# A change to a kernel

A Trainium2 kernel in Tile. Each change is traced through the code before it is run; then its result is given, and at the end why.

## The inputs

From the reference program:

~~~python
D_MODEL = 1024
BATCH = 1
SEQ = 256
DEPTH = 4
DEC_BATCH = 8
DEC_SEQ = 4
PAST_LEN = 1024
PAGE_SIZE = 128
N_MIXERS = 3
N_SWA = (DEPTH + 2) // 3
N_GDN = (DEPTH + 1) // 3
N_HGRN = DEPTH // 3
SWA_HEAD_DIM = 64
SWA_HEADS = D_MODEL // SWA_HEAD_DIM
SWA_KV_HEADS = SWA_HEADS // 4
SWA_GROUP = SWA_HEADS // SWA_KV_HEADS
WINDOW = 128
ROT_DIM = SWA_HEAD_DIM // 4
ROPE_THETA = 500000.0
SWA_IN = (SWA_HEADS + 2 * SWA_KV_HEADS) * SWA_HEAD_DIM
GDN_HEAD_DIM = 128
GDN_QK_HEADS = D_MODEL // GDN_HEAD_DIM
GDN_V_HEADS = 2 * GDN_QK_HEADS
GDN_KEY_DIM = GDN_QK_HEADS * GDN_HEAD_DIM
GDN_V_DIM = GDN_V_HEADS * GDN_HEAD_DIM
GDN_CONV_DIM = 2 * GDN_KEY_DIM + GDN_V_DIM
GDN_CONV = 4
GDN_CHUNK = 64
GDN_IN = GDN_CONV_DIM + GDN_V_DIM + 2 * GDN_V_HEADS
HG_HEAD_DIM = 128
HG_HEADS = D_MODEL // HG_HEAD_DIM
HG_DIM = HG_HEADS * HG_HEAD_DIM
HG_CHUNK = 32
D_FF = ((8 * D_MODEL // 3 + 127) // 128) * 128
NORM_EPS = 1e-6
NEG_INF = -1e30
~~~

The reference program's inputs, by name, type and shape:

~~~text
x_prompt: float32 [1, 256, 1024]
x_sample: float32 [8, 4, 1024]
cache_swa_k: float32 [2, 8, 128, 4, 64]
cache_swa_v: float32 [2, 8, 128, 4, 64]
state_gdn: float32 [1, 8, 16, 128, 128]
state_gdn_conv: float32 [1, 8, 3, 4096]
state_hgrn: float32 [1, 8, 8, 128, 128]
norm_ffn: float32 [4, 2, 1024]
ffn_w_in: float32 [4, 2, 1024, 5632]
ffn_w_out: float32 [4, 2, 2816, 1024]
norm_mix: float32 [4, 1024]
swa_w_in: float32 [2, 1024, 1536]
swa_w_out: float32 [2, 1024, 1024]
swa_sinks: float32 [2, 16]
gdn_w_in: float32 [1, 1024, 6176]
gdn_conv_w: float32 [1, 4, 4096]
gdn_a_log: float32 [1, 16]
gdn_dt_bias: float32 [1, 16]
gdn_norm: float32 [1, 128]
gdn_w_out: float32 [1, 2048, 1024]
hgrn_w_in: float32 [1, 1024, 4096]
hgrn_lb_logits: float32 [4, 1024]
hgrn_norm: float32 [1, 128]
hgrn_w_out: float32 [1, 1024, 1024]
final_norm: float32 [1024]
~~~

## The kernel

This version passes the check below. Parts that the changes do not touch are left out, as marked.

~~~python
from contextlib import ExitStack, contextmanager
from itertools import zip_longest
import concourse.bass as bass
import concourse.tile as tile
from concourse import mybir
from concourse._compat import with_exitstack
F32 = mybir.dt.float32
F32R = mybir.dt.float32r
I32 = mybir.dt.int32
AF = mybir.ActivationFunctionType
ALU = mybir.AluOpType
AX = mybir.AxisListType
# ... lines 13 to 18 left out
class Stream:
    def __init__(self, nc, raw, split, psum):
        self.nc, self.raw, self.split_pool, self.psum = nc, raw, split, psum
        self.chunks, self.jobs = [], []
        self.loaded, self.tiles, self.left = 0, {}, {}
# ... lines 24 to 27 left out
        self.held, self.mms, self.tags = [], [], {}
    def chunk(self, loads):
        self.chunks.append(loads)
        return len(self.chunks) - 1
    def job(self, chunk, view, nk, xs, acc, start, stop, evac=None, m=128):
# ... lines 33 to 37 left out
            t = self.raw.tile([128, 4, CW], F32, tag="raw", name="raw", bufs=RAW)
# ... lines 39 to 42 left out
    def split_to(self, upto):
        while self.nsplit < min(upto, len(self.jobs)):
            j = self.nsplit
            chunk, view, nk, m = *self.jobs[j][:3], self.jobs[j][8]
            self.load(chunk + 1)
            src = view(self.tiles[chunk])
            hi = self.split_pool.tile([128, 4, 128], F32R, tag="hi", name="hi", bufs=AHEAD + 1)
# ... lines 50 to 63 left out
        for evac, acc in self.held:
            evac(acc)
        self.held = []
    def run(self, count, hold=False):
        self.mms = []
        for j in range(self.njob, self.njob + count):
            self.split_to(j + 1 + AHEAD)
            chunk, view, nk, xs, acc, start, stop, evac, m = self.jobs[j]
            hi, lo = self.parts.pop(j)
            if start:
                self.accs[acc] = self.psum.tile([128, 512], F32, tag=self.tags.pop(acc, "acc"), name="acc")
# ... lines 75 to 89 left out
def trunk(ctx: ExitStack, tc: tile.TileContext, I, consts, O):
    nc = tc.nc
    V, S, G, PE = nc.vector, nc.scalar, nc.gpsimd, nc.tensor
    const = ctx.enter_context(tc.tile_pool(name="const", bufs=1))
    slab = ctx.enter_context(tc.tile_pool(name="slab", bufs=16))
    raw = ctx.enter_context(tc.tile_pool(name="raw", bufs=1))
    split = ctx.enter_context(tc.tile_pool(name="split", bufs=1))
    work = ctx.enter_context(tc.tile_pool(name="work", bufs=1))
    small = ctx.enter_context(tc.tile_pool(name="small", bufs=4))
    psum = ctx.enter_context(tc.tile_pool(name="psum", bufs=1, space=bass.MemoryType.PSUM))
# ... lines 100 to 103 left out
    st = Stream(nc, raw, split, Acc)
    def misc(tag="ma"):
        return Acc.tile([128, 512], F32, tag, tag)
# ... lines 107 to 109 left out
    def mx(cols, tag, bufs, name=None, dt=F32):
# ... lines 111 to 120 left out
    def sm(cols, tag, bufs=4):
# ... lines 122 to 131 left out
    ident = cc["ident"]
# ... lines 133 to 150 left out
    def w_in_group(w, c0, key, evacs, m=128):
# ... lines 152 to 163 left out
    def w_out_all(K, loads, srcs, key, evac, k0=0, end=None, mgs=range(4)):
# ... lines 165 to 215 left out
        for _ in range(3):
# ... lines 217 to 228 left out
        ps = misc()
        for c, c0 in enumerate((0, 128, 160)):
# ... lines 231 to 234 left out
        V.tensor_scalar(v, nrm[key]["ps"][:, 0:3], 1.0 / D, EPS, ALU.mult, ALU.add)
# ... lines 236 to 239 left out
        ps = misc()
        for c, (c0, n, i0) in enumerate(TOK):
            PE.matmul(ps[:, c0:c0 + n], r[:, c:c + 1].to_broadcast([128, 128]), ident[:, i0:i0 + n])
        rb = wk([128, T], "rbc")
        S.activation(out=rb, in_=ps[:, :T], func=AF.Copy)
# ... lines 245 to 251 left out
        ps, v = misc(), n["ssq"]
# ... lines 253 to 279 left out
        V.tensor_tensor(out=x[:, m], in0=x[:, m], in1=ps[:, :T], op=ALU.add)
# ... lines 281 to 296 left out
        for c0 in range(0, DFF, CW):
# ... lines 298 to 317 left out
    def swa(i, j):
        key = ("m", i)
        w = I["swa_w_in"][j]
        L = {}
# ... lines 322 to 326 left out
        def cache_unit(b):
# ... lines 328 to 331 left out
            for a in range(2):
                for gp in range(2):
                    PE.transpose(ps[:, (gp * 2 + a) * 128:(gp * 2 + a + 1) * 128],
                                 kc[:, a, gp * 128:(gp + 1) * 128], ident)
            S.activation(out=L["kT8"][:, :, b:b + 2, :], in_=ps.rearrange("p (g b j) -> p g b j", g=2, b=2),
                         func=AF.Copy)
        def tables():
            rb = nrm[key]["rbc"]
            for nm, eng, c in (("C", V, "rc"), ("S", V, "rs")):
                L[c] = mx(T, c, 1)
                eng.tensor_tensor(out=L[c], in0=cc[nm], in1=rb, op=ALU.mult)
            for c in ("rc", "rs"):
                L[c + "q"] = mx(T, c + "q", 1)
                S.activation(out=L[c + "q"], in_=L[c], func=AF.Copy, scale=-SWA_SCALE)
        swap = [(a ^ 8) if a < 16 else a for a in range(32)]
        def rope(dst, ps, q):
# ... lines 348 to 351 left out
            V.tensor_tensor(out=dst, in0=dst, in1=sh, op=ALU.add)
        def ev_kv(ps, m):
            if m == 0:
# ... lines 355 to 357 left out
                L["ktok"] = L["m4"][:, 512:768]
# ... lines 359 to 365 left out
        def ev_q(ps, m):
# ... lines 367 to 373 left out
            if m % 4 == 3:
                for hf in range(2):
                    sample_unit(m // 4, hf)
        def kv_tok_unit():
            kv = L["kv"]
            L["new"] = [mx(1024, "new", 2)[0:8].rearrange("p (a c f) -> p a c f", a=2, c=2)
                        for _ in range(2)]
            ps = misc()
            for c in range(2):
                for gp in range(2):
                    PE.transpose(ps[:, c * 256 + gp * 128:c * 256 + gp * 128 + 128],
                                 kv[:, 2 + gp, c * 128:(c + 1) * 128], ident)
            S.activation(out=L["m4"][:, 0:512], in_=ps, func=AF.Copy)
            ps = misc()
            for gp in range(2):
                PE.transpose(ps[:, gp * 128:gp * 128 + 128], kv[:, gp, 128:256], ident)
            S.activation(out=L["ktok"], in_=ps[:, :256], func=AF.Copy)
            for p in range(4):
                ps = misc()
                for a in range(4):
                    PE.transpose(ps[0:8, a * 128:(a + 1) * 128], kv[:, a, 256 + 8 * p:264 + 8 * p], ident)
                S.activation(out=L["new"][p // 2][:, p % 2], in_=ps[0:8].rearrange("t (a f) -> t a f", a=2), func=AF.Copy)
            nc.sync.dma_start(out=O[2][j, 0].rearrange("t g d -> t (g d)"), in_=L["ktok"])
            nc.sync.dma_start(out=O[3][j, 0].rearrange("t g d -> t (g d)"), in_=L["vtok"][:, 1])
            for a, o in ((0, O[7]), (1, O[8])):
# ... lines 399 to 403 left out
        def soft(ps, cuts, mask, sink):
            e, k = mx(384, "e", 6), len(cuts)
            m, r, es = sm(2, "m"), sm(2, "rs"), sm(2, "es")
            for c, (a, b) in enumerate(cuts):
                V.tensor_tensor_reduce(out=e[:, a:b], in0=ps[:, a:b], in1=mask[c], scale=1.0, scalar=sink[1],
                                       op0=ALU.add, op1=ALU.min, accum_out=m[:, c:c + 1])
            for c, (a, b) in enumerate(cuts):
                S.activation(out=e[:, a:b], in_=e[:, a:b], func=AF.Exp, bias=m[:, c:c + 1],
                             scale=-1.0, accum_out=r[:, c:c + 1])
            S.activation(out=es[:, :k], in_=m[:, :k], func=AF.Exp, bias=sink[0])
            V.tensor_tensor(out=r[:, :k], in0=r[:, :k], in1=es[:, :k], op=ALU.add)
            V.reciprocal(out=r[:, :k], in_=r[:, :k])
            for c, (a, b) in enumerate(cuts):
                V.tensor_scalar_mul(e[:, a:b], e[:, a:b], r[:, c:c + 1])
            return e
        def prompt_unit(gp, hg):
# ... lines 420 to 422 left out
            for c, n in ((0, 128), (128, 256)):
                for h, ps in zip(hs, ss):
                    PE.matmul(ps[:, c:c + n], q[h, tl, c:c + 128], kv[h, gp, 0:n])
            for par in range(2):
                c = j * 16 + 4 * (2 * gp + par) + hg
                es.append(soft(ss[par], ((0, 128), (128, 384)), (cc["maskp"][:, 128:256], cc["maskp"]), [t[:, c:c + 1] for t in sinks]))
            for par in range(2):
                ps = misc()
                for c in range(3):
                    PE.transpose(ps[:, c * 128:(c + 1) * 128], es[par][:, c * 128:(c + 1) * 128], ident)
                t = mx(384, "pt", 6)
                S.activation(out=t, in_=ps[:, :384], func=AF.Copy)
                pt.append(t)
            ps = misc("s")
            for o, a, c, start, stop in ((0, 0, 0, True, True), (128, 0, 128, True, False), (128, 1, 256, False, True)):
                for par, h in enumerate(hs):
# ... lines 439 to 441 left out
            S.activation(out=oh[:, tl, 0:256], in_=ps[:, 0:256], func=AF.Copy)
            V.tensor_tensor(out=ol[:, tl, 0:256], in0=ps[:, 0:256], in1=oh[:, tl, 0:256], op=ALU.subtract)
        def sample_unit(gp, hf):
            kv = L["kv"]
            ps = misc("c%d" % hf)
            cells = [(4 * gp // 2 + i // 2, 2 * hf + i % 2, slice(32 * i, 32 * i + 32)) for i in range(4)]
# ... lines 448 to 454 left out
            for c, n in enumerate((128, 128, 8)):
                PE.transpose(ps[0:n, c * 128:(c + 1) * 128], e[:, c * 128:c * 128 + n], ident)
            t = mx(384, "pt", 6)
            S.activation(out=t[:, 0:256], in_=ps[:, 0:256], func=AF.Copy)
            S.activation(out=t[0:8, 256:384], in_=ps[0:8, 256:384], func=AF.Copy)
# ... lines 460 to 467 left out
            oh, ol = (t[:, :, 256 + 16 * hf:272 + 16 * hf].rearrange("p a (q c) -> p a q c", q=2) for t in L["o"][gp])
            src = ps[:, 0:64].rearrange("p (q a c) -> p a q c", q=2, a=4)
            S.activation(out=oh, in_=src, func=AF.Copy)
            V.tensor_tensor(out=ol, in0=src, in1=oh, op=ALU.subtract)
        def loads(k0, nk, cols):
            r = []
            for par in range(2):
                h = slice(64 * par, 64 * par + 64)
                a = (2 * k0 + 4 * par) * 64
                src = I["swa_w_out"][j][a:a + 256, cols].rearrange("(k p) c -> p k c", p=64)
                r.append(((lambda t, h=h: t[h]), src))
            return r
        def out(evac, k0, end, mgs=range(4)):
            w_out_all(8, loads, lambda k: tuple((lambda e=e: L["o"][k // 4][e][:, k % 4]) for e in range(2)), key,
                      evac, k0, end, mgs)
        def q_jobs(m0):
            for kc in range(2):
                loads = []
                for a in range(2):
                    c0 = (m0 // 4) * 512 + a * 256 + (m0 % 4) * 64
                    src = w[kc * 512:(kc + 1) * 512, c0:c0 + 128].rearrange("(k p) c -> p k c", p=128)
                    loads.append(((lambda t, a=a: t[:, :, a * 128:a * 128 + 128]), src))
                c = st.chunk(loads)
# ... lines 491 to 509 left out
    def gdn(i, j):
        key = ("m", i)
        w = I["gdn_w_in"][j]
        L = {"st": {}, "vs": {}, "vt": {}, "u": {}}
        KQ, z = {}, Slabs(F32)
        oh, ol = Slabs(F32R), Slabs(F32R)
        NV, NW = 16, [12]
        DC = 3
        SP = 6000
        QP, QM = 6000, 4
        ZE = 2
        ZM = 4
        KS = 8
        QG = 6500
        CP, VP, RP = 0, 3000, 0
        def flat(t):
            return t.rearrange("p a t -> p (a t)")
        def px(cols, tag, bufs, name=None, dt=F32):
            return M[1].tile([128, cols], dt, tag=tag, name=name or tag, bufs=bufs)
        def cw_tile(name):
            return px(1024, "cw", 4, name)
        def hs(name):
            return px(256, "sh", 4, name)
        def kq(kh):
            if kh // 2 not in KQ:
                KQ[kh // 2] = flat(half())
            return KQ[kh // 2][:, kh % 2 * 576:kh % 2 * 576 + 576]
        def part(kh, isq):
            t = kq(kh)
            v = t[:, 0:512].rearrange("p (c a s) -> p c a s", c=2, a=4)
            return v[:, :, 1:3] if isq else v[:, :, 0:4:3], t[:, 544:576] if isq else t[:, 512:544]
        def chunk(kh, n, isq):
            c, e = divmod(n, 2)
            at = c * 256 + (64 + e * 64 if isq else e * 192)
            return kq(kh)[:, at:at + 64]
        def as_part(t):
            return t.rearrange("p (c e s) -> p c e s", c=2, e=2)
        def history():
            L["hist"] = flat(half())[:, 0:768].rearrange("p (a e r) -> p a e r", a=8, e=4)
            t = px(1024, "cs", 1)[0:96]
            for e in range(4):
                nc.sync.dma_start(out=t[24 * e:24 * e + 24], in_=I["state_gdn_conv"][j][:, :, e * 1024:e * 1024 + 1024].rearrange("b t c -> (b t) c"))
            for hf in range(2):
                ps = misc()
                for a in range(4):
                    PE.transpose(ps[:, a * 96:a * 96 + 96], t[:, hf * 512 + a * 128:hf * 512 + a * 128 + 128], ident[0:96, 0:96])
                S.activation(out=L["hist"][:, 4 * hf:4 * hf + 4], in_=ps[:, 0:384].rearrange("p (a e r) -> p a e r", a=4, e=4), func=AF.Copy)
        def conv(ps, mt, dst):
            rb = nrm[key]["rbc"]
            n, e = divmod(mt, 4)
            b = px(384, "w", NW[0], "buf")
# ... lines 561 to 566 left out
            a = px(384, "w", NW[0], "acc")
            S.activation(out=a[:, 0:312], in_=b[:, 0:312], func=AF.Identity, scale=cw[:, mt:mt + 1])
            for t in range(1, 4):
                V.scalar_tensor_tensor(out=a[:, 0:312], in0=b[:, t:t + 312], scalar=cw[:, 32 * t + mt:32 * t + mt + 1],
                                       in1=a[:, 0:312], op0=ALU.mult, op1=ALU.add)
# ... lines 572 to 579 left out
            if e == 0:
                L["co"] = mx(108, "co", 2).rearrange("p (r e) -> p r e", e=4)
            G.tensor_copy(out=L["co"][:, 0:3, e], in_=b[:, 256:259])
            G.tensor_copy(out=L["co"][:, 3:27, e].rearrange("p (b s) -> p b s", s=3), in_=bs[:, :, 4:7])
            if e == 3:
                ps = misc()
                PE.transpose(ps[0:108, 0:128], L["co"].rearrange("p r e -> p (r e)"), ident)
                t = px(384, "w", NW[0], "cso")[0:108, 0:128]
                S.activation(out=t, in_=ps[0:108, 0:128], func=AF.Copy)
                cols = slice(mt * 128 - 384, mt * 128 + 128)
                for o, a, b in ((O[5][j, 0], 0, 12), (O[10][j].rearrange("b t c -> (b t) c"), 12, 108)):
                    nc.sync.dma_start(out=o[:, cols].rearrange("r (e c) -> r e c", e=4), in_=t[a:b])
        def sq_unit(a, nm):
            if "smalls" not in L:
                L["smalls"] = mx(200, "smalls", 1)
                L["ssk"], L["eq"], L["irk"] = (L["smalls"][:, c:c + 40] for c in (0, 40, 80))
            ps = misc()
            for m in range(4):
                t, ts = part(4 * a + m, nm == "q")
                sq = px(384, "w", NW[0], "sq")
# ... lines 600 to 602 left out
            ss = px(384, "w", NW[0], "ss")[0:4, 0:T]
            if nm == "q":
# ... lines 605 to 611 left out
            for n in range(4):
                for h in (0, 64):
                    PE.matmul(ps[h:h + 64, n:16:4], ss[:, n * 64:n * 64 + 64], ident[0:4, 0:4])
            for h in range(0, 128, 32):
                PE.matmul(ps[h:h + 32, 16:20], ss[:, 256:T], ident[0:4, 0:4])
            cols = slice(a * 20, a * 20 + 20)
            if nm == "q":
                V.tensor_scalar(L["eq"][:, cols], ps[:, 0:20], 128 * EPS, 128 * EPS * EPS, ALU.mult, ALU.add)
            else:
                V.tensor_scalar(L["ssk"][:, cols], ps[:, 0:20], 1.0, EPS, ALU.mult, ALU.add)
            if a and nm == "k":
# ... lines 623 to 625 left out
                L["c"], L["cdec"] = L["c"][:, 0:48], L["c"][:, 48:96]
# ... lines 627 to 629 left out
                V.tensor_tensor(out=L["cdec"], in0=L["c"], in1=L["dec"], op=ALU.mult)
# ... lines 631 to 638 left out
        def ev_gates(ps, m):
            t = wk([128, T], "ba")
            r4 = px(384, "w", NW[0], "ba4")[:, 0:128]
# ... lines 642 to 647 left out
        def gates_unit(t, r4):
            ps = misc()
            for n in range(4):
                for e in range(2):
                    PE.matmul(ps[64 * e:64 * e + 64, n:64:4], t[:, n * 64:n * 64 + 64], ident[96:128, 96 + e:128:2])
            PE.transpose(ps[:, 64:96], r4, ident[96:128, 96:128])
            gt = mx(288, "gt", 1)
            beta, g, xa, e, u, d = (gt[:, a * 48:a * 48 + 48] for a in range(6))
            for a, b, c in ((0, 32, 0), (32, 48, 64)):
                n = b - a
                S.activation(out=beta[:, a:b], in_=ps[:, c:c + n], func=AF.Exp, scale=-1.0)
                V.tensor_tensor(out=xa[:, a:b], in0=ps[:, c + n:c + 2 * n], in1=dtb[:, a:b], op=ALU.add)
            V.tensor_scalar_add(beta, beta, 1.0)
            V.reciprocal(out=beta, in_=beta)
            V.scalar_tensor_tensor(out=e, in0=xa, scalar=-1.0, in1=xa, op0=ALU.mult, op1=ALU.max)
            S.activation(out=e, in_=e, func=AF.Exp, scale=-1.0)
# ... lines 664 to 669 left out
            V.tensor_tensor(out=g, in0=g, in1=d, op=ALU.add)
            V.scalar_tensor_tensor(out=g, in0=xa, scalar=0.0, in1=g, op0=ALU.max, op1=ALU.add)
            V.tensor_tensor(out=g, in0=g, in1=nea, op=ALU.mult)
            L["beta"], L["g"], L["nP"], L["c"] = beta, g, xa, mx(96, "cd", 1)
        def cumsums():
            g, gs = L["g"][:, 0:32], L["g"][0:32, 32:48]
            gm = px(384, "w", NW[0], "gm")[:, 0:128][0:32]
# ... lines 677 to 688 left out
            L["P"], L["dec"] = ex[:, 0:48], ex[:, 48:96]
            L["egl"] = ex[:, 96:160].rearrange("p (r x) -> p r x", r=2)
            L["Pq"] = ex[:, 288:304]
            L["egs"] = ex[:, 160:288].rearrange("p (b h) -> p b h", b=8)
            V.tensor_scalar_mul(L["nP"], L["P"], -1.0)
# ... lines 694 to 716 left out
        def gram_unit(kh, isq):
            nm, nms, at = ("at", "qks", 256) if isq else ("A", "kks", 0)
            if kh % 4 == 0:
                L[nm, kh // 4] = flat(half())[:, 0:1024].rearrange("p (x i) -> p x i", i=64)
            if kh == 0:
                if not isq:
# ... lines 723 to 735 left out
        def decays():
            L["E"] = M[1].tile([128, 2048], F32, tag="E", name="E", bufs=1).rearrange("p (x i) -> p x i", i=64)
            u2 = cc["u2"].unsqueeze(1).to_broadcast([128, 8, 64])
            banks = []
# ... lines 740 to 766 left out
        def sample_decays():
            A, E = L["iv"] = iv()
# ... lines 769 to 772 left out
        def sample_inverse_unit():
            B, E = L["iv"]
            A, IA = iv()
# ... lines 776 to 788 left out
            ps = small(lambda o, h: PE.transpose(o, B[:, h], ident[0:32, 0:32]))
            S.activation(out=A, in_=ps, func=AF.Copy)
            V.tensor_tensor(out=IA, in0=id3, in1=A, op=ALU.subtract)
            ps = small(lambda o, h: PE.matmul(o, A[:, h], B[:, h]))
            V.tensor_tensor(out=B, in0=ps, in1=id3, op=ALU.add)
            ps = small(lambda o, h: PE.matmul(o, IA[:, h], B[:, h]))
            S.activation(out=A, in_=ps, func=AF.Copy)
            ps = misc("s")
            PE.matmul(ps, cc["rep"][0:32], A.rearrange("p h i -> p (h i)"))
            S.activation(out=L["ts"].rearrange("p h i -> p (h i)"), in_=ps, func=AF.Copy)
        def solve_tiles():
            L["sv"] = A, X, tmp, xc = [px(1024, "sv", 4, nm) for nm in ("A", "X", "tmp", "xc")]
            G.memset(X, 0.0)
            G.memset(X[:, 0:1024:33], 1.0)
        def solve_unit():
            AD, XD, YD = (dram.tile([128, 1024], F32, name=nm) for nm in ("AD", "XD", "YD"))
            def blocks(t, qd):
                return t.rearrange("(x q) (j i) -> q j x i", q=4, j=32)[qd]
            for hh in range(2):
                for qd in range(4):
                    o = 32 * (qd % 2)
                    nc.sync.dma_start(out=blocks(AD, qd)[:, 16 * hh:16 * hh + 16],
                                      in_=L["A", hh][32 * qd:32 * qd + 32, :, o:o + 32])
            A, X, tmp, xc = L["sv"]
            nc.sync.dma_start(out=A, in_=AD)
            A3, X3 = (t.rearrange("p (j i) -> p j i", j=32) for t in (A, X))
            t3 = tmp.rearrange("p (j i) -> p j i", j=32)
            for a in range(31):
                m = a + 1
                cuts = [m, (m + 33) // 2, 32] if m < 30 else [m, 32]
                parts = [(i0, i1, tmp[:, i0 * 32:i0 * 32 + (i1 - i0) * m].rearrange("p (i j) -> p i j", j=m))
                         for i0, i1 in zip(cuts, cuts[1:])]
# ... lines 821 to 829 left out
            for hf in range(2):
                nc.sync.dma_start(out=xc[64 * hf:64 * hf + 32], in_=blocks(XD, 2 * hf))
            for hh in range(2):
                for qd in range(4):
                    o = 32 * (qd % 2)
                    nc.sync.dma_start(out=L["A", hh][32 * qd:32 * qd + 32, :, o:o + 32],
                                      in_=blocks(YD, qd)[:, 16 * hh:16 * hh + 16])
        def merge_unit():
            tmp, xc = L["sv"][2], L["xc"]
            for hh in range(2):
                A, p0, p1, t1 = L["A", hh], misc("c0"), misc("c1"), tmp[:, hh * 512:hh * 512 + 512]
                cells = [(x, slice(x * 32, x * 32 + 32), slice(64 * hf, 64 * hf + 32), slice(64 * hf + 32, 64 * hf + 64))
                         for x in range(16) for hf in range(2)]
                for x, cl, a, b in cells:
                    PE.matmul(p0[b, cl], A[a, x, 32:64], xc[a, 16 * hh + x])
                V.tensor_copy(out=t1[32:64], in_=p0[32:64])
                S.activation(out=t1[96:128], in_=p0[96:128], func=AF.Copy)
                for x, cl, a, b in cells:
                    PE.matmul(p1[a, cl], t1[b, cl], A[b, x, 32:64])
                for a in (0, 64):
                    S.activation(out=A[a:a + 32, :, 32:64], in_=p1[a:a + 32].rearrange("p (x i) -> p x i", x=16),
                                 func=AF.Copy, scale=-1.0)
        def ev_v(ps, m):
            if m % 2 == 0:
                L["v"] = px(768, "v", 2)
# ... lines 855 to 872 left out
        def four(t):
            t4 = hs("four")[:, 0:128]
            S.activation(out=t4.rearrange("p (r t) -> p r t", r=4), in_=t.unsqueeze(1).to_broadcast([128, 4, 32]), func=AF.Copy)
            return t4
        def v_unit(kh, t):
            if kh % 2 == 0:
                L["vt"][kh // 2] = (px(1024, "vt", 3) if kh < 6 else flat(half())[:, 0:1024]).rearrange("p (h n v) -> p h n v", h=2, n=4)
            vs = L["vs"][kh] = px(256, "vs", 3)
            cols, scol = at_chunk(kh)
            ps, p2 = misc(), misc()
            for n in range(4):
                PE.transpose(ps[:, n * 128:n * 128 + 128], t[:, n * 128:n * 128 + 128], ident)
            for e in range(2):
                PE.transpose(p2[:, e * 128:e * 128 + 128], t[:, 512 + e * 128:640 + e * 128], ident)
            for n in range(4):
                S.activation(out=L["vt"][kh // 2][:, kh % 2, n], in_=ps[:, n * 128:n * 128 + 128], func=AF.Identity,
                             scale=L["irk"][:, cols.start + n:cols.start + n + 1])
            S.activation(out=vs, in_=p2[:, 0:256], func=AF.Identity, scale=L["irk"][:, scol])
        def load_state(kh):
            L["st", kh] = t = px(2048, "st", 2).rearrange("p (b r v) -> p b r v", b=8, r=2)
            for r in range(2):
                nc.sync.dma_start(out=t[:, :, r], in_=I["state_gdn"][j, :, 2 * kh + r].rearrange("b k v -> k b v"))
        def head_norm(o, junk, eps, n, tag):
            ssq, v, f = (sm(4, tag + nm)[:, :n] for nm in "svf")
            for a in range(n):
                S.activation(out=junk, in_=o[:, a * 128:a * 128 + 128], func=AF.Square, accum_out=ssq[:, a:a + 1])
            V.scalar_tensor_tensor(out=v, in0=ssq, scalar=1.0 / 128, in1=eps, op0=ALU.mult, op1=ALU.add)
            root(f, v)
            for a in range(n):
                S.activation(out=o[:, a * 128:a * 128 + 128], in_=o[:, a * 128:a * 128 + 128], func=AF.Identity, scale=f[:, a:a + 1])
        def sample_unit(kh):
# ... lines 904 to 908 left out
            kqm, sta = L["kqm"][:, kh % 2], L.pop(("st", kh))
# ... lines 910 to 916 left out
            PE.transpose(pt[:, 0:128], k4, ident)
            kr = px(128, "kr", 2, dt=F32R)
            S.activation(out=kr, in_=pt[:, 0:128], func=AF.Copy)
# ... lines 920 to 926 left out
            rh, vs, os = hs("rh"), L["vs"].pop(kh), px(256, "os", 2)
            for r in range(2):
                h, cl = 2 * kh + r, slice(r * 128, r * 128 + 128)
                S.activation(out=os[:, cl], in_=ps[:, cl], func=AF.Identity, scale=L["Pq"][:, h:h + 1])
                V.scalar_tensor_tensor(out=rh[:, cl], in0=ps[:, cl], scalar=L["nP"][:, 32 + h:33 + h],
                                       in1=vs[:, cl], op0=ALU.mult, op1=ALU.add)
            t4, a4 = hs("t4"), hs("a4")[0:32]
            for dst, src in ((t4, L["ts"]), (a4, L["ats"])):
                n = dst.shape[0]
                S.activation(out=dst.rearrange("p (h r i) -> p h r i", h=2, r=4),
                             in_=src[:, 2 * kh:2 * kh + 2].unsqueeze(2).to_broadcast([n, 2, 4, 32]), func=AF.Copy)
            pw = misc()
            w2 = px(256, "w2", 2, dt=F32R)
            wp = hs("wp")[0:32]
            for r in range(2):
                h, cl = 2 * kh + r, slice(r * 128, r * 128 + 128)
                PE.matmul(pw[:, cl], t4[:, cl], rh[:, cl])
            S.activation(out=wp, in_=pw[0:32, 0:256], func=AF.Copy)
            for r in range(2):
                h, cl = 2 * kh + r, slice(r * 128, r * 128 + 128)
                S.activation(out=w2[:, cl], in_=pw[:, cl], func=AF.Identity, scale=L["cdec"][:, 32 + h:33 + h])
                V.scalar_tensor_tensor(out=w2[64:128, cl], in0=pw[64:128, cl], scalar=L["cdec"][64:128, 32 + h:33 + h],
                                       in1=w2[64:128, cl], op0=ALU.mult, op1=ALU.subtract)
            for r in range(2):
                h, cl = 2 * kh + r, slice(r * 128, r * 128 + 128)
                PE.matmul(pw[:, 256 + r * 128:384 + r * 128], a4[:, cl], wp[:, cl])
            V.tensor_tensor(out=os, in0=pw[:, 256:512], in1=os, op=ALU.add)
            return sta, kr, w2, os
        def sample_rest(kh, sta, kr, w2):
# ... lines 956 to 958 left out
            for b4 in range(0, 8, 4):
                km = px(512, "km", 1, dt=F32R).rearrange("p (b v) -> p b v", b=4)
                G.tensor_tensor(out=km, in0=kr.unsqueeze(1).to_broadcast([128, 4, 128]),
                                in1=cc["m8"][:, b4:b4 + 4].unsqueeze(2).to_broadcast([128, 4, 128]), op=ALU.mult)
                for b in (b4, b4 + 2):
                    ps = misc()
                    for a in range(2):
                        PE.matmul(ps[:, a * 256:a * 256 + 256], km[:, b - b4 + a], w2)
                    t = sta[:, b:b + 2].rearrange("p b r v -> p (b r v)")
                    V.tensor_tensor(out=t, in0=t, in1=ps, op=ALU.add)
            for r in range(2):
                nc.sync.dma_start(out=O[9][j, :, 2 * kh + r].rearrange("b k v -> k b v"), in_=sta[:, :, r])
            if kh + 2 < 8:
                load_state(kh + 2)
        def sample_norm(kh, os):
            c = at_chunk(kh)[1]
            head_norm(os, px(128, "junk", 1), L["eq"][:, c].to_broadcast([128, 2]), 2, "a")
            ps = misc()
# ... lines 977 to 1033 stand in the diff
            S.activation(out=kq(kh)[:, 0:512].rearrange("p (r n s) -> p n r s", r=2, n=4),
                         in_=ps.rearrange("p (n r s) -> p n r s", n=4, r=2), func=AF.Identity, scale=gnorm)
        def ev_z(ps, m):
            if m < ZM:
                S.activation(out=z[m], in_=ps[:, :T], func=AF.Copy)
                G.tensor_tensor(out=z[m], in0=z[m], in1=nrm[key]["rbc"], op=ALU.mult)
            else:
                V.tensor_tensor(out=z[m], in0=ps[:, :T], in1=nrm[key]["rbc"], op=ALU.mult)
            S.activation(out=z[m], in_=z[m], func=AF.Silu)
        def gate(kh):
            m = 2 * kh % 4
            z[2 * kh]
            zt = z.t[kh // 2][:, m:m + 2]
            for a, b, o in ((0, 256, kq(kh)[:, 0:512]), (256, T, kq(kh)[:, 512:576])):
                G.tensor_tensor(out=zt[:, :, a:b], in0=zt[:, :, a:b], in1=o.rearrange("p (r t) -> p r t", r=2), op=ALU.mult)
            for m in (2 * kh, 2 * kh + 1):
                S.activation(out=oh[m], in_=z[m], func=AF.Copy)
                V.tensor_tensor(out=ol[m], in0=z[m], in1=oh[m], op=ALU.subtract)
        def group(c0, ev, m0, n=4):
            w_in_group(w, c0, key, [lambda ps, m=m0 + a: ev(ps, m) for a in range(n)])
        first = len(st.jobs)
        group(6048, ev_gates, 0, 1)
        group(1024, ev_k, 0)
        group(1536, ev_k, 4)
        group(0, ev_q, 0)
        group(512, ev_q, 4)
        for a in range(ZE):
            group(4096 + 512 * a, ev_z, 4 * a)
        for a in range(4):
            group(2048 + 512 * a, ev_v, 4 * a)
        for a in range(ZE, 4):
            group(4096 + 512 * a, ev_z, 4 * a)
        n_in = len(st.jobs) - first
        for evac, k0, k1 in ((add_part, 0, KS), (add_out(key), KS, 16)):
# ... lines 1068 to 1075 stand in the diff
                history()
                norm_run(key, False)
                st.run(34 + 8 * ZE - NJ)
                sample_inverse_unit()
            NW[0] = 7
            with tc.tile_pool(name="late", bufs=1, reuse_waits="tile") as M[1]:
                st.run(16)
                cores(0, 4)
                st.run(16)
                cores(4, 8)
                st.run(32 - 8 * ZE)
                for kh in range(KS // 2):
                    gate(kh)
                st.run(2 * KS)
                for kh in range(KS // 2, 8):
# ... lines 1091 to 1093 left out
    def hgrn(i, j):
        key = ("m", i)
        w = I["hgrn_w_in"][j]
        L = {"v4": {}, "vs": {}}
        q, k, f, z = (Slabs(F32) for _ in range(4))
# ... lines 1099 to 1108 left out
        def scaled(ps, nm):
            t = mx(T, "u", 7, nm)
            V.tensor_tensor(out=t, in0=ps[:, :T], in1=nrm[key]["rbc"], op=ALU.mult)
            return t
        def ev_f(ps, h):
# ... lines 1114 to 1116 left out
            S.activation(out=fz, in_=fz, func=AF.Sigmoid, scale=-1.0)
            V.tensor_scalar(f[h], s, c, lb, ALU.mult, ALU.add)
            S.activation(out=k[h], in_=fz, func=AF.Identity, scale=c)
# ... lines 1120 to 1130 left out
        def hilo(dst, ps, rows):
            S.activation(out=dst, in_=ps, func=AF.Copy)
            for a, n in rows:
                V.tensor_tensor(out=dst[a:a + n], in0=ps[a:a + n], in1=dst[a:a + n], op=ALU.subtract)
        def four(src, tag):
            t = mx(128, tag, 1)
            S.activation(out=t.rearrange("p (r t) -> p r t", r=4),
                         in_=src[:, 256:T].unsqueeze(1).to_broadcast([128, 4, 32]), func=AF.Copy)
            return t
        def v_unit(h, t):
            if h % 4 == 0:
                L["vt", h // 4] = half().rearrange("p a t -> p (a t)")[:, 0:1024].rearrange("p (h c v) -> p h c v", h=4, c=2)
# ... lines 1143 to 1147 left out
            for c in range(2):
                PE.transpose(ps[:, c * 128:c * 128 + 128], t[:, c * 128:c * 128 + 128], ident)
            PE.transpose(ps[:, 256:384], t4, ident)
            S.activation(out=L["vt", h // 4][:, h % 4].rearrange("p c v -> p (c v)"), in_=ps[:, 0:256], func=AF.Copy)
            S.activation(out=L["vs"][32 * (h % 4):32 * (h % 4) + 32, h // 4], in_=ps[32 * (h % 4):32 * (h % 4) + 32, 256:384], func=AF.Copy)
# ... lines 1153 to 1156 left out
        def factors(h):
            F, at = L["F"][:, h % 2], 0
            r, prev = {}, f[h]
            for s, n in ((2, 72), (4, 36), (8, 16), (16, 8)):
                t = F[:, at:at + 4 * n].rearrange("p (n e) -> p n e", e=4)
                at += 4 * n
                l, rt = pairs(prev, 1) if s == 2 else (prev[:, 0:2 * n, 1], prev[:, 0:2 * n, 2])
                V.tensor_tensor(out=t[:, :, 1:3], in0=l.rearrange("p (n e) x -> p n (e x)", e=2) if s == 2 else l.rearrange("p (n e) -> p n e", e=2),
                                in1=rt.rearrange("p (n e) x -> p n (e x)", e=2) if s == 2 else rt.rearrange("p (n e) -> p n e", e=2), op=ALU.mult)
                r[s] = prev = t
            r[32] = F[:, at:at + 8]
            V.tensor_tensor(out=r[32], in0=prev[:, :, 1], in1=prev[:, :, 2], op=ALU.mult)
            return r
        def head_scores(h):
# ... lines 1171 to 1175 left out
            F = factors(h)
# ... lines 1177 to 1180 left out
            for s in (2, 4, 8, 16, 32):
                n = T if s <= 4 else 256
                K[s], Q[s] = mx(T, "W", 14), mx(256, "qb", 2) if s == 32 else mx(T, "W", 14)
                if s == 2:
                    (kl, kr), (dl, dr), (_, fr) = pairs(kh, 1), pairs(K[2], 1), pairs(fh, 1)
                    V.tensor_tensor(out=dl, in0=kl, in1=fr, op=ALU.mult)
                    S.activation(out=dr, in_=kr, func=AF.Copy)
                    (ql, qr), (dl, dr), (fl, _) = pairs(Q[1], 1), pairs(Q[2], 1), pairs(fh, 1)
                    G.tensor_tensor(out=dr, in0=qr, in1=fl, op=ALU.mult)
                    S.activation(out=dl, in_=ql, func=AF.Copy)
# ... lines 1191 to 1210 left out
            at = mx(192, "at", 1)
            at, ams = at[:, 0:96], at[:, 96:192]
# ... lines 1213 to 1217 left out
            V.tensor_reduce(out=at[:, 0:64], in_=am.rearrange("p (l x) -> p x l", l=6), axis=AX.X, op=ALU.add)
            V.tensor_reduce(out=at[s0, 64:96], in_=ams[s0].rearrange("p (l x) -> p x l", l=3), axis=AX.X, op=ALU.add)
            for c in range(2):
                G.tensor_tensor(out=bd[:, c * 128:c * 128 + 128].rearrange("p (n i) -> p n i", n=4),
                                in0=at[:, c * 32:c * 32 + 32].unsqueeze(1).to_broadcast([128, 4, 32]),
                                in1=L["blk"].unsqueeze(2).to_broadcast([128, 4, 32]), op=ALU.mult)
            G.tensor_tensor(out=bd[s0, 256:384].rearrange("p (n i) -> p n i", n=4),
                            in0=at[s0, 64:96].unsqueeze(1).to_broadcast([32, 4, 32]),
# ... lines 1226 to 1228 left out
            for c in range(2):
                PE.transpose(ps[:, c * 128:c * 128 + 128], kd[:, c * 128:c * 128 + 128], ident)
            PE.transpose(ps[:, 256:384], t4, ident)
            H["kdt"] = mx(256, "kdt", 2)
            S.activation(out=H["kdt"], in_=ps[:, 0:256], func=AF.Copy)
            H["k4"] = mx(128, "k4", 2, dt=F32R)
            hilo(H["k4"], ps[:, 256:384], ((32, 32), (96, 32)))
        def head_states(h):
            H = L.pop(("h", h))
            sta, qb, bd, qm = H["sta"], H["qb"], H["bd"], H["qm"]
            vt = L["vt", h // 4][:, h % 4]
# ... lines 1240 to 1242 left out
            for c in range(2):
                for a in range(4):
                    S.activation(out=vm[:, c, a], in_=vt[:, c], func=AF.Copy, scale=L["blk"][:, a:a + 1])
            v4m = mx(1024, "v4m", 1, dt=F32R).rearrange("p (b v) -> p b v", b=8)
            for e in range(8):
                S.activation(out=v4m[:, e], in_=L["v4"][:, h], func=AF.Copy, scale=cc["m8"][:, e:e + 1])
            for c in range(2):
                ps = misc(("c1", "s")[c])
                PE.matmul(ps, H["kdt"][:, c * 128:c * 128 + 128], vm[:, c].rearrange("p n v -> p (n v)"))
                for a in range(4):
# ... lines 1253 to 1255 left out
                    else:
                        V.scalar_tensor_tensor(out=SS[:, n], in0=SS[:, n - 1], scalar=H["end"][:, n:n + 1],
                                               in1=ps[:, a * 128:a * 128 + 128], op0=ALU.mult, op1=ALU.add)
            nc.sync.dma_start(out=O[6][j, 0, h], in_=SS[:, 7])
            po = misc("c1")
            for c in range(2):
                PE.matmul(po[:, c * 128:c * 128 + 128], bd[:, c * 128:c * 128 + 128], vt[:, c], start=c == 0, stop=False)
# ... lines 1263 to 1278 left out
            for c in range(3):
                S.activation(out=o[:, c * 128:c * 128 + 128], in_=po[:, c * 128:c * 128 + 128], func=AF.Identity,
                             scale=r[:, c:c + 1])
# ... lines 1282 to 1302 left out
        for nm, a in "q0 f0 v0 f1 q1 v1 z0 z1".split():
# ... lines 1304 to 1306 left out
        for evac, k0 in ((add_part, 0), (add_out(key), 4)):
# ... lines 1308 to 1325 left out
        for c, (c0, n, p0) in enumerate(rows_y):
# ... lines 1327 to 1334 left out
        for c, (c0, n, p0) in enumerate(rows_y):
# ... lines 1336 to 1343 left out
    seq, gcols, after = [], {}, {}
# ... lines 1345 to 1352 left out
        after[a] = b
    dram = ctx.enter_context(tc.tile_pool(name="dram", bufs=1, space=bass.MemoryType.DRAM))
    cw = const.tile([128, 128], F32, name="cw")
# ... lines 1356 to 1366 left out
        V.tensor_reduce(out=m, in_=lay.rearrange("p l h -> p h l"), axis=AX.X, op=ALU.max)
        V.tensor_tensor(out=p3, in0=lay, in1=m.unsqueeze(1).to_broadcast([128, 4, 8]), op=ALU.subtract)
        S.activation(out=p, in_=p, func=AF.Exp)
        V.tensor_reduce(out=s, in_=p3.rearrange("p l h -> p h l"), axis=AX.X, op=ALU.add)
        V.reciprocal(out=s, in_=s)
        V.tensor_tensor(out=p3, in0=p3, in1=s.unsqueeze(1).to_broadcast([128, 4, 8]), op=ALU.mult)
        V.tensor_copy(out=lb, in_=p3[:, 0])
        for l in (1, 2):
            V.tensor_tensor(out=lb, in0=lb, in1=p3[:, l], op=ALU.add)
        V.tensor_tensor(out=lb, in0=lb, in1=p3[:, 0], op=ALU.subtract)
# ... lines 1377 to 1391 left out
        ps = misc()
        for gp in range(2):
            PE.matmul(ps[:, 128 + 2 * gp:130 + 2 * gp], sel[:, 128 * gp:128 * gp + 128], srow)
        V.tensor_copy(out=sinkr[0], in_=ps[:, 128:132])
        V.tensor_scalar_mul(sink[:, 36:72], sink[:, 0:36], -1.0)
        PE.transpose(ps[:, 256:384], crow, ident)
        V.tensor_copy(out=cw, in_=ps[:, 256:384])
        PE.transpose(ps[:, 384:418], prow, ident[0:34, 0:34])
        V.tensor_copy(out=par, in_=ps[:, 384:418])
        S.activation(out=nea[:, 32:48], in_=nea[:, 32:48], func=AF.Exp)
# ... lines 1402 to 1416 left out
    for hf in range(2):
# ... lines 1418 to 1425 left out
    ps = misc()
    PE.transpose(ps[:, 0:104], rows, ident[0:104, 0:104])
    V.tensor_copy(out=gT, in_=ps[:, 0:104])
    for k in range(8):
        ps = misc(("ma", "c0", "c1", "s")[k % 4])
        for c, n in enumerate((128, 128, 32)):
            PE.transpose(ps[:, c * 128:c * 128 + n], xin[c][0:n, k * 128:(k + 1) * 128], ident[0:n, 0:n])
        V.tensor_copy(out=x[:, k], in_=ps[:, :T])
# ... lines 1434 to 1483 left out
    same = a % 32 // 4 == b % 32 // 4
# ... lines 1485 to 1525 left out
~~~

## The check

Each version is built for the chip and then run in the instruction-level simulator with its race detector on. The run must end, and the outputs must be finite and agree with the reference within bounds. A version can fail by a data race, a semaphore race, a deadlock, NaN or inf, wrong values, a read of memory that it has not written, or a refusal by the build. The simulator fills memory that was never written with NaN and refuses most reads of bytes that still belong to an earlier tile. Tile gives a tile its slot at its first write; tiles of one tag take their slots in the order in which the code first writes them, while other ready work may be reordered; a deadlock over slots is found when the kernel is built. The race detector takes semaphore waits and drains, with what follows from them, as order. Queue order serves between TensorE's matmuls and transposes, except in the row-tile case below; on another engine it does not order a compute instruction's write after an earlier compute instruction's read, whatever the distance. It also counts as data races, when nothing orders them, two engines on one PSUM bank and 32-partition quadrant, reads included; two matmuls from different row tiles of one tiling mode into one bank and quadrant; and two Pool instructions in which different Q7 cores both read or both write the same 16 partitions, the cores being counted from each operand's start partition. A wait on an engine's compute instruction covers its earlier compute instructions. Most reads of SBUF or PSUM bytes last written under another tensor's name are refused, padding included.

## Change 1, to the kernel above

~~~diff
--- before.py
+++ after.py
@@ -977,57 +977,72 @@
             for r in range(2):
                 PE.matmul(ps[:, r * 32:r * 32 + 32], os[:, r * 128:r * 128 + 128], cc["own"])
             S.activation(out=kq(kh)[:, 512:576], in_=ps[:, 0:64], func=AF.Identity, scale=gnorm)
-        def core_unit(kh):
-            u, co = cw_tile("u"), cw_tile("co")
-            ktok, rt, w = u[:, 0:512], u[:, 512:640], u[:, 640:768]
-            o, sp = co[:, 0:512], co[:, 512:768]
-            L["u"][kh] = o, u[:, 0:128]
-            A, at = (L[nm, kh // 4] for nm in ("A", "at"))
+        def core_pair(k0):
             hfs = [(slice(64 * r, 64 * r + 64), slice(128 * r, 128 * r + 128)) for r in range(2)]
-            ps = misc("c%d" % (kh % 2))
+            units = []
+            for kh in (k0, k0 + 1):
+                u, co = cw_tile("u"), cw_tile("co")
+                units.append((kh, kh - k0, u[:, 0:512], u[:, 512:640], u[:, 640:768], co[:, 0:512], co[:, 512:768]))
+                L["u"][kh] = co[:, 0:512]
+            for kh, e, ktok, *_ in units:
+                ps = misc("c%d" % e)
+                for n in range(4):
+                    for hf, cl in hfs:
+                        PE.matmul(ps[hf, n * 128:n * 128 + 128], chunk(kh, n, False), ident)
+                for n in range(4):
+                    x = 4 * kh + n
+                    S.activation(out=ktok[:, n * 128:n * 128 + 128], in_=ps[:, n * 128:n * 128 + 128], func=AF.Identity, scale=L["cdec"][:, x:x + 1])
+            banks = [misc("c%d" % e) for e in range(2)]
             for n in range(4):
-                for hf, cl in hfs:
-                    PE.matmul(ps[hf, n * 128:n * 128 + 128], chunk(kh, n, False), ident)
-            for n in range(4):
-                x = 4 * kh + n
-                S.activation(out=ktok[:, n * 128:n * 128 + 128], in_=ps[:, n * 128:n * 128 + 128], func=AF.Identity, scale=L["cdec"][:, x:x + 1])
-            ps = misc("c%d" % (kh % 2))
-            for n in range(4):
-                x, xa = 4 * kh + n, 4 * (kh % 4) + n
-                rhs = L["vt"][kh // 2][:, kh % 2, n]
-                on = o[:, n * 128:n * 128 + 128]
-                if n == 3 and kh % 4:
-                    core_norm(kh - 1)
+                if n == 1 and k0 % 4:
+                    core_norm(k0 - 2)
+                    core_norm(k0 - 1)
+                rhs = [L["vt"][kh // 2][:, kh % 2, n] for kh, *_ in units]
                 if n:
-                    for isq in range(2):
-                        for hf, cl in hfs:
-                            PE.matmul(ps[hf, isq * 128:isq * 128 + 128], chunk(kh, n, isq), sp[:, cl])
-                    V.scalar_tensor_tensor(out=rt, in0=ps[:, 0:128], scalar=L["nP"][:, x:x + 1], in1=rhs, op0=ALU.mult, op1=ALU.add)
-                    S.activation(out=on, in_=ps[:, 128:256], func=AF.Identity, scale=L["P"][:, x:x + 1])
-                    rhs = rt
-                for hf, cl in hfs:
-                    PE.matmul(ps[hf, 256:384], A[hf, xa], rhs[hf])
-                S.activation(out=w, in_=ps[:, 256:384], func=AF.Copy)
-                pn = ps[:, 0:128], misc("s")[:, 0:128]
-                for (hf, cl), p in zip(hfs, pn):
-                    PE.matmul(p, ktok[hf, n * 128:n * 128 + 128], w[hf])
-                for hf, cl in hfs:
-                    PE.matmul(ps[hf, 384:512], at[hf, xa], w[hf])
-                for r, (hf, cl) in enumerate(hfs):
+                    for kh, e, *_, sp in units:
+                        for isq in range(2):
+                            for hf, cl in hfs:
+                                PE.matmul(banks[e][hf, isq * 128:isq * 128 + 128], chunk(kh, n, isq), sp[:, cl])
+                    for kh, e, ktok, rt, w, o, sp in units:
+                        x = 4 * kh + n
+                        V.scalar_tensor_tensor(out=rt, in0=banks[e][:, 0:128], scalar=L["nP"][:, x:x + 1], in1=rhs[e], op0=ALU.mult, op1=ALU.add)
+                    for kh, e, ktok, rt, w, o, sp in units:
+                        x = 4 * kh + n
+                        S.activation(out=o[:, n * 128:n * 128 + 128], in_=banks[e][:, 128:256], func=AF.Identity, scale=L["P"][:, x:x + 1])
+                        rhs[e] = rt
+                for kh, e, *_ in units:
+                    for hf, cl in hfs:
+                        PE.matmul(banks[e][hf, 256:384], L["A", kh // 4][hf, 4 * (kh % 4) + n], rhs[e][hf])
+                for kh, e, ktok, rt, w, o, sp in units:
+                    S.activation(out=w, in_=banks[e][:, 256:384], func=AF.Copy)
+                s = misc("s")
+                pn = [(banks[e][:, 0:128], s[:, e * 128:e * 128 + 128]) for e in range(2)]
+                for kh, e, ktok, rt, w, o, sp in units:
+                    for (hf, cl), p in zip(hfs, pn[e]):
+                        PE.matmul(p, ktok[hf, n * 128:n * 128 + 128], w[hf])
+                for kh, e, ktok, rt, w, o, sp in units:
+                    for hf, cl in hfs:
+                        PE.matmul(banks[e][hf, 384:512], L["at", kh // 4][hf, 4 * (kh % 4) + n], w[hf])
+                for kh, e, ktok, rt, w, o, sp in units:
+                    x = 4 * kh + n
+                    for r, (hf, cl) in enumerate(hfs):
+                        if n:
+                            V.scalar_tensor_tensor(out=sp[:, cl], in0=sp[:, cl], scalar=L["egl"][:, r, x:x + 1],
+                                                   in1=pn[e][r], op0=ALU.mult, op1=ALU.add)
+                        else:
+                            V.tensor_copy(out=sp[:, cl], in_=pn[e][r])
+                for kh, e, ktok, rt, w, o, sp in units:
+                    on = o[:, n * 128:n * 128 + 128]
                     if n:
-                        V.scalar_tensor_tensor(out=sp[:, cl], in0=sp[:, cl], scalar=L["egl"][:, r, x:x + 1],
-                                               in1=pn[r], op0=ALU.mult, op1=ALU.add)
+                        V.tensor_tensor(out=on, in0=banks[e][:, 384:512], in1=on, op=ALU.add)
                     else:
-                        V.tensor_copy(out=sp[:, cl], in_=pn[r])
-                if n:
-                    V.tensor_tensor(out=on, in0=ps[:, 384:512], in1=on, op=ALU.add)
-                else:
-                    S.activation(out=on, in_=ps[:, 384:512], func=AF.Copy)
-            nc.sync.dma_start(out=O[4][j, 0, 2 * kh:2 * kh + 2].rearrange("r k v -> k r v"), in_=sp.rearrange("p (r v) -> p r v", r=2))
+                        S.activation(out=on, in_=banks[e][:, 384:512], func=AF.Copy)
+            for kh, *_, sp in units:
+                nc.sync.dma_start(out=O[4][j, 0, 2 * kh:2 * kh + 2].rearrange("r k v -> k r v"), in_=sp.rearrange("p (r v) -> p r v", r=2))
         def core_norm(kh):
-            o, junk = L["u"].pop(kh)
+            o = L["u"].pop(kh)
             c = at_chunk(kh)[0]
-            head_norm(o, junk, L["eq"][:, c], 4, "b")
+            head_norm(o, px(128, "junk", 1), L["eq"][:, c], 4, "b")
             ps = misc("s")
             for n in range(4):
                 PE.transpose(ps[:, n * 128:n * 128 + 128], o[:, n * 128:n * 128 + 128], ident)
@@ -1068,8 +1083,9 @@
             w_out_all(16, rows_of(I["gdn_w_out"][j]), lambda m: ((lambda: oh[m]), (lambda: ol[m])), key, evac, k0, k1)
         def cores(a, b):
             with tc.high_priority(PRIO):
-                for kh in range(a, b):
-                    core_unit(kh)
+                for kh in range(a, b, 2):
+                    core_pair(kh)
+                core_norm(b - 2)
                 core_norm(b - 1)
         def run():
             with tc.tile_pool(name="early", bufs=1, reuse_waits="tile") as M[1]:
~~~

### Trace

1. The diff, hunk by hunk.
- `core_unit(kh)` becomes `core_pair(k0)`. It takes four "cw" tiles per call (`u`, `co` for k0 and k0+1); `ktok, rt, w` are in `u`, and `o` (0:512) and `sp` (512:768) are in `co`.
- PSUM: tags "c0" and "c1" serve the two heads. One "s" tile per n now carries both heads, at `s[:, e * 128:e * 128 + 128]`.
- The norms move from `n == 3 and kh % 4`, one head, to `n == 1 and k0 % 4`, two heads.
- The output DMA from `sp` follows both heads.
- `core_norm`: its junk leaves `u[:, 0:128]` for `px(128, "junk", 1)`.
- `cores(a, b)` steps by 2 and ends with norms b-2 and b-1.

2. Indices. `cores(0, 4)` runs k0 = 0 and 2; `cores(4, 8)` runs 4 and 6. Norms: k0 = 2 calls norms 0 and 1, and the tail calls 2 and 3; k0 = 6 calls 4 and 5, and the tail calls 6 and 7. Each `L["u"]` entry is popped once. For k0 = 2, n = 3, kh = 3: x = 15, and the A index is 4*3+3 = 15, the last of 16. `L["vt"][kh // 2][:, kh % 2, n]` has the old form, and a pair shares kh // 2. The indexing is sound.

3. Does each unit read only bytes already written? At n = 0, rhs is vt and no `sp` is read; `V.tensor_copy(out=sp[:, cl], in_=pn[e][r])` writes both 128-column halves. At n = 1 `sp` is read by the matmuls and updated afterwards. `o` at each n is written by the activation before the add, or directly at n = 0. `rt` is written before `rhs[e] = rt` sends the A matmul to it. Junk is output only, apart from the accumulation. Every read has a writer under its own name.

4. PSUM row tiles. `PE.matmul(p, ktok[hf, ...], w[hf])` has K = 64. Could the shared "s" bank receive two row tiles? For r = 0 the target is `banks[e][:, 0:128]` with rows 0–63. For r = 1 it is the "s" tile with rows 64–127, for both e. All writes into "s" therefore come from one row tile, in disjoint columns, and nothing accumulates across them. Each c bank receives only r = 0 of this kind. That suspicion closes at `zip(hfs, pn[e])`.

5. Two heads on separate banks. Head 0 reads "c0" while TensorE writes "c1": different banks. Inside "s", the VectorE copies of head 0 may meet head 1's matmuls in the same bank. Both access one tile, and the tracker serializes same-bank pairs of two engines within a tensor. No collision remains.

6. Operand legality. Each `scalar_tensor_tensor` has one PSUM tensor input and one SBUF one, within the limit that the Trainium skill's PSUM page states, one PSUM tensor input per VectorE instruction. Outputs are fp32 in SBUF. The junk tile adds at most 512 bytes per partition, and `sample_norm` already uses that tag and size.

7. Slots of "cw": `px(1024, "cw", 4, name)`, four slots. First writes for k0 = 0, in code order: u0 and u1 at the `ktok` activations, then co0 and co1 at the n = 0 `sp` copies. All four slots are taken. For k0 = 2: u2 and u3 are first written at `ktok`, taking the slots of u0 and u1, whose last readers are the n = 3 matmuls of pair 0 (junk no longer lies there). co2 is first written at n = 0 by `V.tensor_copy(out=sp[:, cl], in_=pn[e][r])`. At that point the slots hold u2, u3, co0 and co1, and u2 is needed until n = 3. co2 must therefore wait for co0 or co1.

8. When is co0 released? Its last reader is in `core_norm(0)`: `head_norm` rewrites `o`, then `PE.transpose(ps[:, n * 128:n * 128 + 128], o[:, ...], ident)` reads it into `ps = misc("s")`. The code places this at n == 1, after the n = 0 copies. Can it be scheduled earlier? The head_norm part can: it needs co0, "eq" and junk, and no "s" slot. The transposes need an "s" slot.

9. Order of the "s" tag. Code order for k0 = 2 is: the n = 0 `s` tile, first written by the `p` matmuls; then core_norm(0)'s `ps`; then core_norm(1)'s; then the n = 1 `s`. First writes of one tag keep that order, so the n = 0 tile holds an "s" slot first. It is released only when the `tensor_copy` of `pn[e][1]` has read it for e = 0 and 1, and those copies write co2 and co3.

10. With a single "s" slot the chain closes: copy into co2 → needs co0 or co1 released → transposes of core_norm(0) or core_norm(1) → need the "s" slot → needs the n = 0 `s` released → needs the copies into co2 and co3. co1 offers no way round, since norm 1 uses the same tag and comes later.

11. How many slots has "s"? The `Acc` definition is in the left-out lines 100 to 103. The printed lines still bear on it. The pool is `bufs=1`, and `misc` gives no count. `w_in_group` is passed four evacuations at a time, which points to four accumulators under "acc". The Trainium skill gives PSUM eight banks. Four for "acc" plus one each for "ma", "c0", "c1" and "s" make eight. The setup loop cycling through `("ma", "c0", "c1", "s")[k % 4]` fits four single-bank tags, as does `merge_unit` taking "c0" and "c1" for its two open tiles. One slot is strongly indicated, though not printed.

12. Did the old placement have the cycle? With `core_unit(2)`, u2 and co2 took the slots of u0 and co0. Norm 0 stood in unit 1 at n == 3, before that step's `misc("s")`, and wrote no new "cw" tile. At unit 1 the four tiles u0, co0, u1 and co1 fit exactly. Norm 0 thus preceded co2's first write, and its "s" tile preceded unit 2's. The old order was free of the cycle; the new one puts the norm's "s" tile behind a tile that waits for it.

13. The remaining place, `cores(4, 8)`: norms 2 and 3 come at the tail of the first call, before pair 4's "s" tiles, so k0 = 4 passes. k0 = 6 repeats the cycle of k0 = 2.

14. Weighing. Values, operands, row tiles and reads close. The slot cycle at k0 = 2, n = 0 depends on no timing: "cw" is exactly full, and "s" is ordered against it. It would fall away if "s" had a second bank, which the eight-bank count speaks against. The forecast is a deadlock over slots, found when the kernel is built.

Verdict before the run: it deadlocks (chance of passing: 11 in 100).

### Result

The version deadlocked.

~~~text
DeadlockException: Deadlock detected!
Tile c0_13451 (needed by I-13452, InstMatmult from kernel.py::991) is waiting for a slot of tag 'c0' (without tag= or offset=, a tile's tag is its name) of pool 'psum' (bufs=1); all of that tag's slots are held by c0_12394.
Tile co_12365 (needed by I-12411, InstTensorCopy from kernel.py::1033) is waiting for a slot of tag 'cw' of pool 'late' (bufs=4); all of that tag's slots are held by co_12211, co_12213, u_12364, u_12366.
Tile s_12431 (needed by I-12432, InstMatmult from kernel.py::1048) is waiting for a slot of tag 's' (without tag= or offset=, a tile's tag is its name) of pool 'psum' (bufs=1); all of that tag's slots are held by s_12402.
Tile c1_13464 (needed by I-13465, InstMatmult from kernel.py::991) is waiting for a slot of tag 'c1' (without tag= or offset=, a tile's tag is its name) of pool 'psum' (bufs=1); all of that tag's slots are held by c1_12395.
Tile acc_13287 (needed by I-13288, InstMatmult from kernel.py::79) is waiting for a slot of tag 'acc' (without tag= or offset=, a tile's tag is its name) of pool 'psum' (bufs=3); all of that tag's slots are held by acc_13010, acc_13090, acc_13211.
Tile hi_13300 (needed by I-13302, InstActivation from kernel.py::55) is waiting for a slot of tag 'hi' (without tag= or offset=, a tile's tag is its name) of pool 'split' (bufs=3); all of that tag's slots are held by hi_13205, hi_13224, hi_13283.
Tile st_12877 (needed by I-12878, InstDMACopy from kernel.py::894) is waiting for a slot of tag 'st' (without tag= or offset=, a tile's tag is its name) of pool 'late' (bufs=2); all of that tag's slots are held by st_12083, st_12677.
Tile raw_13839 (needed by I-13840, InstDMACopy from kernel.py::40) is waiting for a slot of tag 'raw' (without tag= or offset=, a tile's tag is its name) of pool 'raw' (bufs=4); all of that tag's slots are held by raw_13008, raw_13027, raw_13209, raw_13228.
[cut]
~~~

## Trying a fix

Steps 7 to 10 found this: co_12365 waits behind co_12211 and co_12213 in full 'cw', s_12431 behind s_12402 in one-slot 's'. Both norms must precede the pair's n = 0 's' tile and `co` writes; moving their guard supplies that for k0 = 2 and 6.

~~~diff
--- before.py
+++ after.py
@@ -995,5 +995,5 @@
             banks = [misc("c%d" % e) for e in range(2)]
             for n in range(4):
-                if n == 1 and k0 % 4:
+                if n == 0 and k0 % 4:
                     core_norm(k0 - 2)
                     core_norm(k0 - 1)
~~~

In code order both norms now finish with co0 and co1, and with their 's' tiles, before the new pair opens its 's' tile or writes co2 and co3. u0 and u1 were free already, so four 'cw' slots suffice. No tile or size is added. What remains is a second fault that the build deadlock hid, such as a race around the shared 's' bank or the 'junk' tile; the printed order shows none, so passing is likely. Chance of passing: 88 in 100.

The patched version passed the check.

The run confirms that the build now orders every slot and that the values hold; the patched version was not run on a chip. The patch cures the fault. It gives up the norms' place after the pair's n = 0 step, and keeps the interleaving of the two heads. "Both norms must precede" is true only with these slots: more slots for `co` could also break the cycle.

## Why change 1 failed

The check's own text gives the deciding rule: tiles of one tag are first written in the code's order, so a norm's "s" tile cannot pass an earlier one. Before the change, `core_norm(kh - 1)` stood in the next unit at n == 3, ahead of that step's `misc("s")` and of the first write of any tile that needed the normed head's slots.

On a chip. The build stops while the instructions are being ordered, so no program exists and nothing reaches a chip.

The trace in hindsight. The forecast was right. Steps 8 to 10 decided it, and the patched version bears them out: with the norms placed first, the same slots suffice.

Step 11 is false in part: "four accumulators under "acc"" is wrong, since the message prints 'acc' with bufs=3, one for "ma" is wrong too, since the left-out lines give it two, and the sum of eight banks as built there fails; step 14 leans on the same count. That step rested on left-out lines. The single "s" slot it argued for is right: the message prints bufs=1 for 's', which settles the doubt. The message also confirms the holders of the four "cw" slots that step 7 named.

To carry over. When a change moves a consumer later, list for each full tag which instructions free its tiles, and check that at least one of them does not wait, directly or through the slots of other full tags, for a write of the waiting tile.
